# A change to a kernel

A Trainium2 kernel in raw Bass. Each change is traced through the code before it is run; then its result is given, and at the end why.

## The inputs

From the reference program:

~~~python
D_MODEL = 1024
BATCH = 1
SEQ = 256
DEPTH = 2
N_MIXERS = 2
N_MAMBA = (DEPTH + 1) // 2
N_MOBA = DEPTH // 2
SSM_EXPAND = 2
SSM_D_INNER = SSM_EXPAND * D_MODEL
SSM_HEAD_DIM = 64
SSM_HEADS = SSM_D_INNER // SSM_HEAD_DIM
SSM_GROUPS = 8
SSM_HEADS_PER_GROUP = SSM_HEADS // SSM_GROUPS
SSM_STATE = 128
SSM_CONV = 4
SSM_CHUNK = 256
SSM_CONV_DIM = SSM_D_INNER + 2 * SSM_GROUPS * SSM_STATE
SSM_IN_DIM = SSM_D_INNER + SSM_CONV_DIM + SSM_HEADS
ATTN_HEAD_DIM = 64
ATTN_HEADS = D_MODEL // ATTN_HEAD_DIM
MOBA_BLOCK = 256
MOBA_TOPK = 3
MOBA_Q_CHUNK = 16
ALIBI_MAX_BIAS = 8.0
D_FF = 2816
RMS_EPS = 1e-6
N_CONV_LAYERS = (DEPTH + N_MIXERS - 1) // N_MIXERS
N_NSA_LAYERS = DEPTH // N_MIXERS
CONV_WIDTH = 31
N_HEADS = 16
HEAD_DIM = 64
N_KV = 4
GROUP = N_HEADS // N_KV
ROT_DIM = HEAD_DIM // 4
ROPE_THETA = 500000.0
CMP_LEN = 32
CMP_STRIDE = 16
CMP_HIDDEN = 256
SEL_LEN = 64
SEL_TOPK = 16
WINDOW = 512
Q_BLOCK = 128
FFN_CONV_WIDTH = 3
EPS = 1e-6
PROJ_COLS = sum(PROJ_SIZES)
def setup_inputs(seed=0):
    out = dict(first_inputs(seed))
    for name, value in second_inputs(seed + 1).items():
        if name != "x":
            out[name + "_2"] = value
    return out
def setup_inputs(seed=0):
    import zlib
    import numpy as np
    out = dict(_drawn_inputs(seed))
    spreads = {}
    factors = {'ssm_conv_b': 6.036,
     'ssm_d': 4.882,
     'ssm_norm_w': 2.967,
     'conv_b_pw1_2': 3.838,
     'conv_ln_b_2': 4.021,
     'nsa_q_norm_2': 8.0,
     'nsa_kc_norm_2': 8.0,
     'nsa_ks_norm_2': 8.0,
     'nsa_kw_norm_2': 8.0,
     'nsa_pe_k_2': 8.0,
     'ffn_b_dw_2': 4.318}
    for name, (base, spread) in spreads.items():
        noise = np.random.default_rng([zlib.crc32(name.encode()), seed]).standard_normal(out[name].shape)
        drawn = base * np.exp(spread * noise) if base else spread * noise
        out[name] = __import__('jax').numpy.asarray(drawn.astype(out[name].dtype))
    for name, factor in factors.items():
        out[name] = (out[name] * factor).astype(out[name].dtype)
    return out
~~~

## The kernel

This version passes the check below. Parts that the changes do not touch are left out, as marked.

~~~python
from contextlib import ExitStack
import numpy as np
import concourse.bass as bass
from concourse import mybir
F32 = mybir.dt.float32
BF16 = mybir.dt.bfloat16
F32R = mybir.dt.float32r
ALU = mybir.AluOpType
ACT = mybir.ActivationFunctionType
AX_X = mybir.AxisListType.X
P = 128
L = 256
D = 1024
KD = D // P
# ... lines 15 to 17 left out
INNER = 2048
# ... lines 19 to 25 left out
NCMP = 15
# ... lines 27 to 36 left out
AT_SLOT = {}
SLOTS = 0
for _name, _n in LAYERS:
    AT_SLOT[_name] = SLOTS
# ... lines 41 to 52 left out
NSMALL = KD * SH + KD * 48 + 4 * HD
# ... lines 54 to 84 left out
        for half in (0, 8):
# ... lines 86 to 103 left out
def build(nc, x_in, vec_in, small_in, con_in, mod_in, w_in, out):
    with ExitStack() as ctx:
        def sb(name, shape, dt=F32):
            return ctx.enter_context(nc.sbuf_tensor(name, shape, dt))
        def sem(name):
            return ctx.enter_context(nc.semaphore(name))
# ... lines 110 to 114 left out
        small = sb("small", [P, NSMALL])
# ... lines 116 to 119 left out
        X = sb("X", [P, KD, L])
        h_at = nc.sbuf_base
        H = sb("H", [P, KD, L])
        rstd = sb("rstd", [P, 2 * L])
        rtok = sb("rtok", [P, 2])
        modv = sb("modv", [P, 24])
        modsc = sb("modsc", [P, KD])
# ... lines 127 to 146 left out
        H_hi = rounded("H_hi", 10 * L, KD, L)
        H_lo = nc.alloc_sbuf_tensor_at("H_lo", [P, KD, L], F32R, offset=h_at)
# ... lines 149 to 193 left out
        stat = ctx.enter_context(nc.psum_tensor("stat", [P, 512], F32))
# ... lines 195 to 197 left out
        def v1(name, col=0, n=1):
            return vec[:, VEC[name] + col:VEC[name] + col + n]
# ... lines 200 to 202 left out
        vec_landed, con_landed, small_landed, x_landed = (sem(s) for s in (
            "vec_landed", "con_landed", "small_landed", "x_landed"))
# ... lines 205 to 209 left out
        modvec_ready = sem("modvec_ready")
# ... lines 211 to 219 left out
        xn_ready = sem("xn_ready")
        h_ready = sem("h_ready")
# ... lines 222 to 228 left out
        raw_ready = sem("raw_ready")
# ... lines 230 to 250 left out
        v_done = sem("v_done")
# ... lines 252 to 258 left out
        NSA_HEADS = [(j // 4 * 2 + half) * 4 + j % 4 for j in range(KD) for half in (0, 1)]
# ... lines 260 to 271 left out
        def _(sp):
            sp.dma_start(vec[:, :], vec_in).then_inc(vec_landed, 16)
            def load_mod(n, m, wait):
                if wait is not None:
                    sp.wait_ge(mod_used, wait)
                sp.dma_start(mring[:, n % MRING, :, :], mod_in[m]).then_inc(mod_landed[n % MRING], 16)
            for n in range(MRING):
# ... lines 279 to 289 stand in the diff
                    sp.wait_ge(slot_done, (it - 1) * RING + j + 1)
                    sp.dma_start(ring[:, j, :], w_in[it * RING + j]).then_inc(slot_landed[j], 16)
                for j in range(MRING):
                    load_mod(j, it * MRING + (MSLOTS - MRING) + j, it * MRING + (MSLOTS - 2 * MRING) + j + 1)
            with sp.Fori(MIX + 1, SLOTS // RING) as it:
                for j in range(RING):
                    sp.wait_ge(slot_done, (it - 1) * RING + j + 1)
                    sp.dma_start(ring[:, j, :], w_in[it * RING + j]).then_inc(slot_landed[j], 16)
            sp.wait_ge(x_ready, XR["end"])
            sp.dma_start(out, X[:, :, :]).then_inc(out_stored, 16)
            sp.wait_ge(out_stored, 16)
        @block.gpsimd
        def _(pool):
# ... lines 303 to 305 left out
            def fold(m, it):
                n0 = m * MSLOTS
                for i in range(MSLOTS):
# ... lines 309 to 311 left out
                    for e in range(2):
                        k = 2 * kp + e
                        w = mring[:, i % MRING, e, :]
                        if k == 0:
                            order.link(pool.tensor_tensor(dst, w, cact[:, k:k + 1].to_broadcast([P, D]), ALU.mult))
                        else:
                            order.link(pool.tensor_tensor(modprod[:, :], w, cact[:, k:k + 1].to_broadcast([P, D]), ALU.mult))
                            ins = pool.tensor_tensor(dst, dst, modprod[:, :], ALU.add)
# ... lines 320 to 332 left out
        def _(pe):
            state = dict(h=0, free=0, sq=0, mod=0, misc=0, split=0, hid=0, rcp=0)
# ... lines 335 to 338 left out
            def reduce_mod():
                m = state["mod"]
                pe.wait_ge(mod_used, MSLOTS * (m + 1))
                for j in range(24):
                    ins = mm(misc[:, j:j + 1], modacc[:, m % 2, j * P:(j + 1) * P], ones[:, 0:1],
                             start=True, stop=True, skip_group_check=True)
                ins.then_inc(mod_reduced, 1)
                state["mod"] += 1
            def sum_tiles(src, n):
                for m in range(n):
                    state["sq"] += 1
                    pe.wait_ge(sq_ready, state["sq"])
                    for tt in range(2):
                        ins = mm(stat[:, tt:tt + 1], src[:, m, tt * P:(tt + 1) * P], ones[:, 0:1],
                                 start=(m == 0 and tt == 0), stop=(m == n - 1), skip_group_check=True)
                ins.then_inc(stat_ready, 1)
                state["rcp"] += 1
                pe.wait_ge(rcp_ready, state["rcp"])
                for tt in range(2):
# ... lines 358 to 366 stand in the diff
                for k in range(KD):
                    if first:
                        state["h"] += 1
                        pe.wait_ge(h_ready, state["h"])
                    for e in range(2):
                        ins = mm(bank[:, e * L:(e + 1) * L], w[:, k * L + e * P:k * L + (e + 1) * P], src[:, k, :],
                                 start=(k == 0 and e == 0), stop=(k == KD - 1), skip_group_check=True)
                ins.then_inc(slot_done, 1)
            def three(dst, w, cols, x_hi, x_lo, start, stop):
                hi, lo = w_hi[w][:, cols], w_lo[w][:, cols]
# ... lines 377 to 383 stand in the diff
                def gate_up(s, it=0):
                    f = hidden_tile(s)
                    pe.wait_ge(split_ready, s0 + s + 1 + it * 6)
                    if f >= 2:
                        pe.wait_ge(pair_free, f0 + f - 1 + it * 4)
                    for k in range(KD):
                        if s == 0:
                            state["h"] += 1
                            pe.wait_ge(h_ready, state["h"])
                        for e in range(2):
                            ins = three(up[:, f % 2, e * L:(e + 1) * L], s % 3,
                                        slice(k * L + e * P, k * L + (e + 1) * P), H_hi[:, k, :], H_lo[:, k, :],
                                        start=(k == 0 and e == 0), stop=(k == KD - 1))
                    ins.then_inc(slot_done, 1)
                def down(s, p, it=0, last=False):
                    pe.wait_ge(split_ready, s0 + s + 1 + it * 6)
                    pe.wait_ge(hid_ready, f0h + 2 * p + 2 + it * 4)
                    for m in range(KD):
                        for e in range(2):
                            h = (2 * p + e) % 4
                            ins = three(acc_t(m), s % 3, slice((e * KD + m) * P, (e * KD + m + 1) * P),
                                        hid_hi[:, h, :], hid_lo[:, h, :], start=False, stop=False)
                        if last and m % 2 and m < KD - 1:
                            ins.then_inc(down_ready, 1)
                    ins.then_inc(slot_done, 1)
                f0h = state["hid"]
                gate_up(0)
                gate_up(1)
                with pe.Fori(0, ROUNDS) as it:
                    for s in (2, 5):
# ... lines 414 to 419 stand in the diff
                state["split"] += FSLOTS
            def project_out(n0, src):
                for j in range(4):
                    w = landed(n0 + j)
                    for k in range(KD):
                        if j == 0:
                            state["h"] += 1
                            pe.wait_ge(h_ready, state["h"])
# ... lines 428 to 437 left out
            def ssm(n0):
                pe.wait_ge(small_landed, 16)
                wdt = small[:, 0:KD * SH].rearrange("p (k n) -> p k n", k=KD)
                for k in range(KD):
                    state["h"] += 1
                    pe.wait_ge(h_ready, state["h"])
                    ins = mm(misc[0:SH, 0:L], wdt[:, k, :], H[:, k, :], start=(k == 0), stop=(k == KD - 1),
# ... lines 445 to 447 left out
                pair(n0, up[:, 0, :], H)
                pair(n0 + 1, up[:, 1, :], H)
                for n in range(2, RING):
                    pe.wait_ge(pair_free, f0 + n - 1)
                    pair(n0 + n, up[:, n % 2, :], H)
                with pe.Fori(0, 3) as it:
                    for n in range(RING, 2 * RING):
                        pe.wait_ge(pair_free, f0 + n - 1 + it * RING)
                        pair(n0 + n, up[:, n % 2, :], H, it)
# ... lines 457 to 507 left out
                    mm(bc[:, P:L], dta_hi[:, 1, h:h + 1].to_broadcast([P, P]), tri_r[:, L:TRI], start=False,
                       stop=False, skip_group_check=True)
                    mm(bc[:, P:L], dta_lo[:, 1, h:h + 1].to_broadcast([P, P]), tri_r[:, L:TRI], start=False,
                       stop=True, skip_group_check=True).then_inc(bc_ready, 1)
                    if h >= 2:
                        y(h - 2)
# ... lines 514 to 519 stand in the diff
                        if m == 0:
                            state["h"] += 1
                            pe.wait_ge(h_ready, state["h"])
                        ins = mm(acc_t(m), w[:, k * P:(k + 1) * P], Z[:, k, :], start=(k == 0 and m % 2 == 0),
                                 stop=(k == KI - 1), skip_group_check=True)
                    ins.then_inc(slot_done, 1)
            def value_pairs(n0, count):
                for j in range(count):
                    pe.wait_ge(pair_free, state["free"] - 1)
                    w = landed(n0 + j)
                    for k in range(KD):
                        for tt in range(2):
                            ins = mm(up[:, state["free"] % 2, tt * L:(tt + 1) * L], H[:, k, tt * P:(tt + 1) * P],
# ... lines 533 to 536 left out
            def pairs(n0, count):
                for j in range(count):
                    if j >= 2:
                        pe.wait_ge(pair_free, state["free"] - 1)
                    pair(n0 + j, up[:, state["free"] % 2, :], H, first=(j == 0))
                    state["free"] += 1
            def attention(units, base):
                units = list(units)
                n = len(units)
                for u in range(n + 3):
# ... lines 547 to 564 left out
                    if u >= 3:
# ... lines 566 to 568 left out
                        if a["first"] and a["base"] == 0 and a["tile"] >= 2:
                            pe.wait_ge(h_ready, state["h"] + a["tile"] - 1)
                        dst = up[a["base"]:a["base"] + HD, a["tile"] % 2, 0:L]
                        v = a["vcol"]
                        if a["cmp"] is not None and a["first"]:
# ... lines 574 to 576 left out
                        mm(dst, V[:, 0, v:v + HD], PT[:, t % 2, 0:L], start=(a["first"] and a["cmp"] is None),
                           stop=False, skip_group_check=True)
                        mm(dst[:, P:L], V[:, 1, v:v + HD], PT[:, t % 2, L:TRI], start=False, stop=a["last"],
                           skip_group_check=True).then_inc(o_done, 1)
            def moba(n0):
                pairs(n0, 8)
# ... lines 583 to 588 stand in the diff
                sum_tiles_plain(CV)
                sum_tiles(H, KD)
                project_out(n0 + 8, CV)
            def sum_tiles_plain(src):
                for m in range(KD):
                    state["h"] += 1
                    pe.wait_ge(h_ready, state["h"])
                    ins = mm(stat[:, 0:L], ones[:, :], src[:, m, :], start=(m == 0), stop=(m == KD - 1),
# ... lines 597 to 603 left out
            def nsa(n0):
# ... lines 605 to 613 left out
                pe.wait_ge(con_landed, 16)
                wgl = small[:, SMALL["w_gl"]:SMALL["w_gl"] + KD * 48].rearrange("p (k n) -> p k n", k=KD)
                misc_wait()
                for k in range(KD):
                    state["h"] += 1
                    pe.wait_ge(h_ready, state["h"])
                    for tt in range(2):
                        ins = mm(misc[:, tt * 48:(tt + 1) * 48], H[:, k, tt * P:(tt + 1) * P], wgl[:, k, :],
                                 start=(k == 0 and tt == 0), stop=(k == KD - 1), skip_group_check=True)
                misc_step(ins)
                for j in range(8):
                    if j >= 2:
                        pe.wait_ge(pair_free, state["free"] - 1)
                    pair(n0 + j, up[:, state["free"] % 2, :], H)
# ... lines 628 to 631 left out
                for c, (src, second) in enumerate(((KC, "ck2"), (VC, "cv2"))):
# ... lines 633 to 638 left out
                    for m in range(2):
                        w = landed(n0 + 10 + 2 * c + m)
                        for k in range(16):
                            ins = mm(stat[:, 60 * m:60 * m + 60], w[:, k * P:(k + 1) * P], zk[:, k, :],
                                     start=(k == 0 and m == 0), stop=(k == 15), skip_group_check=True)
                        ins.then_inc(slot_done, 1)
                    w2 = small[:, SMALL[second]:SMALL[second] + 2 * HD].rearrange("p (k n) -> p k n", k=2)
                    state["h"] += 1
                    pe.wait_ge(h_ready, state["h"])
# ... lines 648 to 675 left out
                        ins = pe.transpose(up[:, g // 2, ((g % 2) * 2 + tt) * P:((g % 2) * 2 + tt + 1) * P],
                                           pc[:, tt, g * P:(g + 1) * P], ident)
                misc_step(ins)
                misc_wait()
                attention(units_nsa(), UNITS["nsa"])
# ... lines 681 to 708 stand in the diff
            state = dict(x=0, h=0, xn=0, stat=0, free=0, hid=0, silu=0, dwc=0, misc=0, aux_v=0, mod=0)
            order = Chain(act, s_done)
            def root(width):
                state["stat"] += 1
                act.wait_ge(stat_ready, state["stat"])
                act.activation(rtok[:, :], stat[:, 0:2], ACT.Sqrt, scale=1.0 / width,
                               bias=eps[:, 0:1]).then_inc(root_ready, 1)
            def norm(scale, shift=None, mod=False, dest=H, own=False, first=False, parts=False):
                for m in range(KD):
                    if own:
                        act.wait_ge(h_ready, state["h"] - KD + m + 1)
                    elif first:
                        act.wait_ge(x_landed, 16)
                    else:
                        state["x"] += 1
                        act.wait_ge(x_ready, state["x"])
                    act.activation(H[:, m, :], X[:, m, :], ACT.Square).then_inc(sq_ready, 1)
                root(D)
                if mod:
                    state["mod"] += 1
                    act.wait_ge(modvec_ready, state["mod"])
                for m in range(KD):
# ... lines 731 to 740 stand in the diff
                    ins.then_inc(raw_ready if parts else h_ready, 1)
                    state["h"] += 1
            def mod_norm(first=False, parts=False):
                norm(lambda m: modsc[:, m:m + 1], lambda m: modv[:, m:m + 1], mod=True, first=first, parts=parts)
            def high(n0, s, it=0):
# ... lines 746 to 749 left out
                act.activation(w_hi[s % 3][:, :], ring[:, n % RING, :], ACT.Copy).then_inc(hi_ready, 1)
            def ffn(n0, conv=False):
                high(n0, 2)
                def after(s, it):
                    f = hidden_tile(s)
                    if f is not None:
                        a = act_buf[:, f % 2, :]
                        if conv:
                            act.wait_ge(dwc_ready, state["dwc"] + f + 1 + it * 4)
                            act.activation(a, a, ACT.Silu).then_inc(silu_ready, 1)
                        else:
                            act.wait_ge(slot_done, n0 + s + 1 + it * 6)
                            if f >= 2:
                                act.wait_ge(hid_ready, state["hid"] + f - 1 + it * 4)
                            act.activation(a, up[:, f % 2, 0:L], ACT.Silu).then_inc(silu_ready, 1)
                    if s + 3 + 6 * (it if isinstance(it, int) else 0) < FSLOTS:
                        high(n0, s + 3, it)
                    if f is not None:
                        act.wait_ge(pair_free, state["free"] + f + 1 + it * 4)
                        if f >= 2:
                            act.wait_ge(slot_done, n0 + 3 * (f // 2) - 1 + it * 6)
                        act.activation(hid_hi[:, f % 4, :], a, ACT.Copy).then_inc(hid_hi_ready, 1)
                for s in range(2):
                    after(s, 0)
                with act.Fori(0, ROUNDS - 1) as it:
                    for s in range(2, 8):
                        after(s, it)
                for s in range(2, 8):
                    after(s, ROUNDS - 1)
                state["free"] += NF
                state["hid"] += NF
                if conv:
                    state["dwc"] += NF
# ... lines 783 to 785 left out
            def ssm(n0):
                aux_wait()
                act.activation(dts[0:SH, 1, :], dts[0:SH, 1, :], ACT.Exp).then_inc(aux_s, 1)
                act.activation(negA, v1("a_log")[0:SH, :], ACT.Exp).then_inc(aux_s, 1)
                act.wait_ge(aux_s, 2)
                act.activation(dtx[0:SH, 0, :], dts[0:SH, 1, :], ACT.Ln, bias=ones[0:SH, 0:1]).then_inc(aux_s, 1)
                f0 = state["free"]
                with act.Fori(0, 8) as it:
                    for j in range(2):
                        act.wait_ge(pair_free, f0 + 1 + j + it * 2)
                        v = XBC[:, bass.ds(it * 4 + 2 * j, 2), :]
                        act.activation(v, v, ACT.Silu).then_inc(silu_ready, 1)
                with act.Fori(0, 4) as it:
                    for j in range(2):
                        act.wait_ge(slot_done, n0 + 17 + j + it * 2)
                        act.activation(Z[:, bass.ds(it * 4 + 2 * j, 2), :], up[:, j, :].rearrange("p (a t) -> p a t", a=2),
                                       ACT.Silu).then_inc(pair_free, 1)
                state["free"] += 24 + 8
                state["silu"] += 16
                act.wait_ge(misc_used, 1)
                act.activation(tri_r[:, :], cs("tri", 0, TRI), ACT.Copy).then_inc(aux_s, 1)
                def square(m):
                    act.wait_ge(y_free, 0 + m + 1)
                    act.activation(XBC[:, m, :], Z[:, m, :], ACT.Square).then_inc(sq_ready, 1)
                for h in range(SH):
                    act.wait_ge(seg_ready, h + 1)
                    act.activation(Wd[:, h % 4, :], Wd[:, h % 4, :], ACT.Exp).then_inc(exp_ready, 1)
                    if h >= 6 and h % 2 == 0:
                        square((h - 6) // 2)
                for m in range(SH // 2 - 3, SH // 2):
                    square(m)
                root(INNER)
            def attention(units, base):
                units = list(units)
                n = len(units)
                for u in range(n + 2):
                    if u < n:
                        act.wait_ge(max_ready, base["u"] + u + 1)
                        b = u % 3
                        for tt, (c0, c1) in enumerate(((0, P), (P, TRI))):
                            ins = act.activation(Pb[:, b, c0:c1], Pb[:, b, c0:c1], ACT.Exp, bias=nmax[:, b, tt:tt + 1],
                                                 accum_out=psum_[:, b, tt:tt + 1])
                        ins.then_inc(pexp_ready, 1)
                    if u >= 2:
# ... lines 830 to 833 left out
                        act.activation(PT[:, t % 2, :], acc[:, 2 + t % 2, 0:TRI], ACT.Copy).then_inc(pt_ready, 1)
            def evacuate(n, dst, scale=1.0):
                act.wait_ge(slot_done, n + 1)
                act.activation(dst, up[:, state["free"] % 2, :].rearrange("p (a t) -> p a t", a=2), ACT.Copy,
                               scale=scale).then_inc(pair_free, 1)
                state["free"] += 1
            def moba(n0):
                for j in range(4):
                    evacuate(n0 + j, Q[:, 2 * j:2 * j + 2, :], HD ** -0.5)
                for j in range(4):
                    evacuate(n0 + 4 + j, K[:, 2 * j:2 * j + 2, :])
                for j in range(4):
                    evacuate(n0 + 8 + j, V[:, :, j * L:(j + 1) * L])
                attention(units_moba(), UNITS["moba"])
                state["h"] += KD
            def conformer(n0):
                for m in range(KD):
                    act.wait_ge(slot_done, n0 + m + 1)
                    if m >= 2:
                        act.wait_ge(pair_free, state["free"] - 1)
                    act.activation(sgb[:, m % 2, :], up[:, state["free"] % 2, L:2 * L], ACT.Sigmoid,
                                   bias=v1("b_pw1", KD + m)).then_inc(silu_ready, 1)
                    state["free"] += 1
                state["h"] += KD
                state["stat"] += 1
                for m in range(KD):
                    aux_wait()
                    act.activation(H[:, m, :], CV[:, m, :], ACT.Square).then_inc(sq_ready, 1)
                root(D)
                for m in range(KD):
                    state["xn"] += 1
                    act.wait_ge(xn_ready, state["xn"])
                    act.activation(CV[:, m, :], CV[:, m, :], ACT.Silu, scale=v1("ln_g", m),
                                   bias=v1("ln_b", m)).then_inc(h_ready, 1)
                    state["h"] += 1
            def head_root(n):
                state["misc"] += 1
                act.wait_ge(misc_ready, state["misc"])
                act.activation(rstd[:, 0:n], misc[:, 0:n], ACT.Sqrt, scale=1.0 / HD,
                               bias=eps[:, 0:1]).then_inc(root_ready, 1)
            def nsa(n0):
# ... lines 875 to 890 left out
                for c in range(2):
                    state["misc"] += 1
                    act.wait_ge(slot_done, n0 + 12 + 2 * c)
                    if c == 0:
                        act.activation(hidc.rearrange("p m n -> p (m n)"), stat[:, 0:120], ACT.Silu).then_inc(h_ready, 1)
# ... lines 896 to 899 left out
                    else:
                        act.activation(hidc.rearrange("p m n -> p (m n)"), stat[:, 0:120], ACT.Silu).then_inc(aux_s, 1)
# ... lines 902 to 907 left out
            act.activation(cact[:, :], v1("c", 0, KD), ACT.Silu).then_inc(cact_ready, 1)
            act.wait_ge(setup_done, 3)
            def gated_ffn(name, first=False):
                if not first:
                    high(AT_SLOT[name], 0)
                    high(AT_SLOT[name], 1)
                mod_norm(first=first, parts=True)
                if first:
                    high(AT_SLOT[name], 0)
                    high(AT_SLOT[name], 1)
                ffn(AT_SLOT[name])
            def plain_ffn(name, i):
                high(AT_SLOT[name], 0)
                high(AT_SLOT[name], 1)
                norm(lambda m: v1("ffn_g", i * KD + m), parts=True)
                ffn(AT_SLOT[name], conv=True)
            gated_ffn("ffn0", first=True)
            mod_norm()
            ssm(AT_SLOT["ssm"])
# ... lines 927 to 930 left out
            moba(AT_SLOT["moba"])
            gated_ffn("ffn3")
            norm(lambda m: v1("final_g", m), dest=X)
            norm(lambda m: v1("mix_g", m), own=True)
            conformer(AT_SLOT["conf"])
            plain_ffn("cffn0", 0)
            norm(lambda m: v1("mix_g", KD + m))
            nsa(AT_SLOT["nsa"])
            plain_ffn("cffn1", 1)
        @block.vector
        def _(dve):
            state = dict(root=0, free=0, silu=0, misc=0, mod=0, down=0, aux_s=3, split=0, hid=0, raw=0, rcp=0)
            order = Chain(dve, v_done)
            link = order.link
            def low(n0, s, it=0):
                n = n0 + s
                dve.wait_ge(hi_ready, state["split"] + s + 1 + it * 6)
                dve.tensor_tensor(w_lo[s % 3][:, :], ring[:, n % RING, :], w_hi[s % 3][:, :].bitcast(F32),
                                  ALU.subtract).then_inc(split_ready, 1)
            def inverse_root():
                state["root"] += 1
                dve.wait_ge(root_ready, state["root"])
# ... lines 953 to 959 stand in the diff
                    link(dve.tensor_tensor(modv[:, :], misc[:, 0:24], v1("mod_b", mod * 24, 24), ALU.add))
                    link(dve.tensor_scalar(gate[:, :], modv[:, 16:24], half, None, ALU.mult))
# ... lines 962 to 976 stand in the diff
                                                   in1=X[:, m, :], op0=ALU.mult, op1=ALU.add)
                elif how == "bias":
                    ins = dve.scalar_tensor_tensor(out=X[:, m, :], in0=acc_t(m), scalar=v1("b_pw2", m),
                                                   in1=X[:, m, :], op0=ALU.add, op1=ALU.add)
                else:
                    ins = dve.tensor_tensor(X[:, m, :], acc_t(m), X[:, m, :], ALU.add)
                ins.then_inc(x_ready, 1)
            def update_ffn(n0, how, then=None):
                if then is not None:
                    low(then, 0)
                    low(then, 1)
                for m in range(KD):
# ... lines 989 to 991 left out
                    elif m == KD - 2:
# ... lines 993 to 1001 left out
            def ffn(n0, i=None, then=None):
                low(n0, 2)
                links = 0 if i is None else 8
                def after(s, it):
                    f = hidden_tile(s)
                    if f is not None:
                        o, a = act_buf[:, f % 2, :], up[:, f % 2, 0:L]
                        if i is not None:
                            def col(name, c):
                                if f < 2:
                                    return v1(name, c + f)
# ... lines 1013 to 1016 left out
                            w = [col("ffn_dw", (3 * i + j) * NF) for j in range(3)]
                            link(dve.tensor_scalar(o, a, w[2], col("ffn_db", i * NF), ALU.mult, ALU.add))
                            link(dve.scalar_tensor_tensor(out=o[:, 1:L], in0=a[:, 0:L - 1], scalar=w[1],
                                                          in1=o[:, 1:L], op0=ALU.mult, op1=ALU.add))
                            dve.scalar_tensor_tensor(out=o[:, 2:L], in0=a[:, 0:L - 2], scalar=w[0], in1=o[:, 2:L],
                                                     op0=ALU.mult, op1=ALU.add).then_inc(dwc_ready, 1)
                        dve.wait_ge(silu_ready, state["silu"] + f + 1 + it * 4)
                        dve.tensor_tensor(o, o, up[:, f % 2, L:2 * L], ALU.mult).then_inc(pair_free, 1)
                    if s + 3 + 6 * (it if isinstance(it, int) else 0) < FSLOTS:
                        low(n0, s + 3, it)
                    if f is not None:
                        dve.wait_ge(hid_hi_ready, state["hid"] + f + 1 + it * 4)
                        dve.tensor_tensor(hid_lo[:, f % 4, :], o, hid_hi[:, f % 4, :].bitcast(F32),
                                          ALU.subtract).then_inc(hid_ready, 1)
# ... lines 1031 to 1046 left out
                update_ffn(n0, "gate" if i is None else "plain", then)
# ... lines 1048 to 1050 left out
            def ssm(n0):
# ... lines 1052 to 1054 left out
                link(dve.tensor_scalar(v, misc[0:SH, 0:L], v1("dt_bias")[0:SH, :], None, ALU.add))
                dve.scalar_tensor_tensor(out=e, in0=v, scalar=-1.0, in1=v, op0=ALU.mult,
                                         op1=ALU.min).then_inc(aux_v, 1)
                dve.wait_ge(aux_s, 3)
                link(dve.tensor_scalar(u, e, 1.0, -1.0, ALU.add, ALU.add))
                link(dve.tensor_tensor(lnu, lnu, e, ALU.mult))
                link(dve.scalar_tensor_tensor(out=e, in0=u, scalar=0.0, in1=e, op0=ALU.is_equal, op1=ALU.mult))
# ... lines 1062 to 1067 left out
                dve.tensor_scalar(e, dt, negA, None, ALU.mult).then_inc(misc_used, 1)
# ... lines 1069 to 1103 left out
                dve.tensor_tensor(dta_lo[:, :, :], dtT[:, 2:4, :], dta_hi[:, :, :].bitcast(F32),
                                  ALU.subtract).then_inc(dta_ready, 1)
                for j in range(8):
                    dve.wait_ge(xt_ready, j + 1)
                    dve.tensor_tensor(
# ... lines 1109 to 1111 left out
                        ALU.mult).then_inc(pair_free, 1)
                state["free"] += 8
                def weight(h):
# ... lines 1115 to 1117 left out
                    dve.tensor_tensor(Wd[:, h % 4, :], Wd[:, h % 4, :], acc[:, 2 + (h // HPG) % 2, 0:TRI],
                                      ALU.mult).then_inc(w_ready, 1)
                def gated(m):
# ... lines 1121 to 1123 left out
                    dve.tensor_tensor(Z[:, m, :], Z[:, m, :], Yt[:, m % 2, :], ALU.mult).then_inc(y_free, 1)
                for h in range(SH):
# ... lines 1126 to 1130 left out
                    dve.scalar_tensor_tensor(out=Wd[:, h % 4, L:TRI], in0=acc[:, h % 2, P:L],
                                             scalar=acT[:, 1, h:h + 1], in1=cs("mask_sq", L, TRI), op0=ALU.subtract,
                                             op1=ALU.add).then_inc(seg_ready, 1)
# ... lines 1134 to 1141 left out
                for m in range(KI):
                    dve.scalar_tensor_tensor(out=Z[:, m, :], in0=Z[:, m, :], scalar=v1("ssm_norm", m),
                                             in1=stat[:, L:2 * L], op0=ALU.mult, op1=ALU.mult).then_inc(h_ready, 1)
                update_slots(n0 + 24, 1, "gate")
            def attention(units, base):
# ... lines 1147 to 1157 left out
                def take(t):
                    a = units[t]
                    if a["last"] and a["base"] == HD:
                        dve.wait_ge(o_done, base["u"] + t + 1)
                        dve.tensor_copy(O[:, a["tile"], :], up[:, a["tile"] % 2, 0:L]).then_inc(h_ready, 1)
                for u in range(n + 4):
                    if u < n:
# ... lines 1165 to 1168 left out
                        if a["slope"] is not None:
                            dve.scalar_tensor_tensor(out=Pb[:, b, :], in0=cs("dist", 0, TRI), scalar=a["slope"],
                                                     in1=acc[:, u % 2, 0:TRI], op0=ALU.mult,
                                                     op1=ALU.add).then_inc(mask_done, 1)
                        else:
                            dve.tensor_tensor(Pb[:, b, :], acc[:, u % 2, 0:TRI], cs("mask_qk", 0, TRI),
                                              ALU.add).then_inc(mask_done, 1)
# ... lines 1176 to 1183 left out
            def moba(n0):
                state["free"] += 12
                attention(units_moba(), UNITS["moba"])
                update_slots(n0 + 12, 2, "gate")
            def conformer(n0):
                link(dve.memset(UP[:, :, 0:30], 0.0))
                for m in range(KD):
                    state["silu"] += 1
                    dve.wait_ge(silu_ready, state["silu"])
                    dve.scalar_tensor_tensor(out=UP[:, m, 30:30 + L], in0=up[:, state["free"] % 2, 0:L],
                                             scalar=v1("b_pw1", m), in1=sgb[:, m % 2, :], op0=ALU.add,
                                             op1=ALU.mult).then_inc(pair_free, 1)
                    state["free"] += 1
                    dve.wait_ge(pair_free, state["free"])
                    link(dve.tensor_scalar(CV[:, m, :], UP[:, m, 0:L], v1("w_dw", m), v1("b_dw", m), ALU.mult, ALU.add))
                    for tap in range(1, 31):
                        ins = dve.scalar_tensor_tensor(out=CV[:, m, :], in0=UP[:, m, tap:tap + L],
                                                       scalar=v1("w_dw", tap * KD + m), in1=CV[:, m, :], op0=ALU.mult,
                                                       op1=ALU.add)
                        if tap < 30:
                            link(ins)
                        else:
                            ins.then_inc(h_ready, 1)
                state["stat"] = UNITS["stat_at_conf"] + 1
                dve.wait_ge(stat_ready, state["stat"])
                link(dve.tensor_scalar(rstd[:, L:2 * L], stat[:, 0:L], 1.0 / D, None, ALU.mult))
                for m in range(KD):
                    dve.tensor_tensor(CV[:, m, :], CV[:, m, :], rstd[:, L:2 * L], ALU.subtract).then_inc(aux_v, 1)
                inverse_root()
                for m in range(KD):
                    dve.tensor_tensor(CV[:, m, :], CV[:, m, :], stat[:, L:2 * L], ALU.mult).then_inc(xn_ready, 1)
                update_slots(n0 + 8, 2, "bias")
# ... lines 1216 to 1221 left out
            def nsa(n0):
# ... lines 1223 to 1228 left out
                for j in range(6):
# ... lines 1230 to 1239 left out
                    dve.tensor_tensor(dst, dst, rot, ALU.add).then_inc(misc_used, 1)
                state["free"] += 10
                for c, (pe_name, src) in enumerate((("pe_k", KC), ("pe_v", VC))):
# ... lines 1243 to 1260 left out
                    else:
# ... lines 1262 to 1269 left out
                        ins.then_inc(h_ready, 1)
# ... lines 1271 to 1276 left out
                for tt in range(2):
                    add = cs("cmp_add", tt * 32, tt * 32 + NCMP).unsqueeze(1).unsqueeze(1).to_broadcast([P, 2, 4, NCMP])
                    for half in range(2):
                        link(dve.tensor_tensor(
                            p3[:, tt].rearrange("p (a b r) n -> p a b r n", a=2, b=2)[:, :, half, :, 0:NCMP],
                            acc[:, 2 * tt + half, 0:L].rearrange("p (a r n) -> p a r n", a=2, n=32)[:, :, :, 0:NCMP],
                            add, ALU.add))
                    link(dve.tensor_reduce(st32[:, 0, tt * AH:(tt + 1) * AH], p3[:, tt, :, 0:NCMP], AX_X, ALU.max))
                    ins = dve.tensor_tensor(
                        p3[:, tt, :, 0:NCMP], p3[:, tt, :, 0:NCMP],
                        st32[:, 0, tt * AH:(tt + 1) * AH].unsqueeze(2).to_broadcast([P, AH, NCMP]), ALU.subtract)
# ... lines 1288 to 1292 left out
                for tt in range(2):
                    one = cs("cmp_one", tt * 32, tt * 32 + 32).unsqueeze(1).to_broadcast([P, AH, 32])
                    link(dve.tensor_tensor(p3[:, tt], p3[:, tt], one, ALU.mult))
                    link(dve.tensor_reduce(st32[:, 0, tt * AH:(tt + 1) * AH], p3[:, tt], AX_X, ALU.add))
# ... lines 1297 to 1299 left out
                link(dve.tensor_tensor(st32[:, 0, :].rearrange("p (a h) -> p a h", a=2),
                                       st32[:, 0, :].rearrange("p (a h) -> p a h", a=2), g3, ALU.mult))
                for tt in range(2):
                    ins = dve.tensor_tensor(
                        p3[:, tt], p3[:, tt],
                        st32[:, 0, tt * AH:(tt + 1) * AH].unsqueeze(2).to_broadcast([P, AH, 32]), ALU.mult)
# ... lines 1306 to 1316 left out
            for i in range(MSLOTS):
# ... lines 1318 to 1320 left out
                for e in range(2):
                    k = 2 * kp + e
                    w = mring[:, i % MRING, e, :]
                    if k == 0:
                        link(dve.tensor_scalar(dst, w, cact[:, k:k + 1], None, ALU.mult))
                        continue
                    ins = dve.scalar_tensor_tensor(out=dst, in0=w, scalar=cact[:, k:k + 1], in1=dst, op0=ALU.mult,
                                                   op1=ALU.add)
# ... lines 1329 to 1334 left out
            dve.wait_ge(con_landed, 16)
            norm(0, 0.5, parts=True)
            low(0, 0)
            low(0, 1)
            ffn(AT_SLOT["ffn0"])
            norm(1)
            ssm(AT_SLOT["ssm"])
            norm(2, 0.5, parts=True)
            ffn(AT_SLOT["ffn1"], then=AT_SLOT["ffn2"])
            norm(3, 0.5, parts=True)
            ffn(AT_SLOT["ffn2"])
            norm(4)
            moba(AT_SLOT["moba"])
            norm(5, 0.5, parts=True)
            ffn(AT_SLOT["ffn3"])
# ... lines 1350 to 1360 stand in the diff
    "moba": dict(u=0),
    "nsa": dict(u=AH),
    "misc_at_nsa": 3,
    "stat_at_conf": 9,
}
def kernel(x, c, norm_g, mod_w, mod_b, ffn_w_gate, ffn_w_up, ffn_w_down, ssm_w_in, ssm_conv_w, ssm_conv_b,
# ... lines 1367 to 1385 left out
    vecs = dict(c=cols(c), norm_g=cols(norm_g), mod_b=cols(mod_b), conv_w=cols(A(ssm_conv_w)[0, :, 0]),
                conv_b=cols(ssm_conv_b), dt_bias=pad(ssm_dt_bias), a_log=pad(ssm_a_log),
                ssm_d=cols(np.repeat(A(ssm_d)[0], HD)[None]), ssm_norm=cols(ssm_norm_w),
                final_g=cols(A(final_norm_g)[None]), mix_g=cols(mix_norm_g_2), ffn_g=cols(ffn_norm_g_2),
# ... lines 1390 to 1401 left out
    small = np.concatenate([w_in[:, :, INNER + 4096:].reshape(P, -1), nsa_in[:, :, at[7]:].reshape(P, -1),
# ... lines 1403 to 1421 left out
    heads = [(j // 4 * 2 + half) * 4 + j % 4 for j in range(KD) for half in (0, 1)]
    q_cols = np.concatenate([np.arange(h * HD, (h + 1) * HD) for h in heads])
    pw1 = ktiles(conv_w_pw1_2[0])
    stream = {
        "ffn0": swiglu(0, 0),
        "ssm": wide(w_in[:, :, INNER:INNER + 4096]) + wide(w_in[:, :, :INNER]) + wide(ktiles(ssm_w_out[0]), P),
        "ffn1": swiglu(0, 1),
        "ffn2": swiglu(1, 0),
        "moba": wide(ktiles(attn_w_qkv[0])) + wide(ktiles(attn_w_out[0])),
        "ffn3": swiglu(1, 1),
        "conf": both(pw1[:, :, :D], pw1[:, :, D:]) + wide(ktiles(conv_w_pw2_2[0])),
# ... lines 1433 to 1440 left out
    arrays = {"in_x": cols(A(x)[0]).reshape(P, L, KD).transpose(0, 2, 1), "in_vectors": vec, "in_small": small, "in_constants": constants(),
# ... lines 1442 to 1450 left out
~~~

## The check

Each version is built for the chip and then run in the instruction-level simulator with its race detector on. The run must end, and the outputs must be finite and agree with the reference within bounds. A version can fail by a data race, a semaphore race, a deadlock, NaN or inf, wrong values, a read of memory that it has not written, or a refusal by the build. The simulator fills memory that was never written with NaN and refuses most reads of bytes that still belong to an earlier tile. The race detector takes semaphore waits and drains, with what follows from them, as order. Queue order serves between TensorE's matmuls and transposes, except in the row-tile case below; on another engine it does not order a compute instruction's write after an earlier compute instruction's read, whatever the distance. It also counts as data races, when nothing orders them, two engines on one PSUM bank and 32-partition quadrant, reads included; two matmuls from different row tiles of one tiling mode into one bank and quadrant; and two Pool instructions in which different Q7 cores both read or both write the same 16 partitions, the cores being counted from each operand's start partition. A wait on an engine's compute instruction covers its earlier compute instructions. Most reads of SBUF or PSUM bytes last written under another tensor's name are refused, padding included.

## Change 1, to the kernel above

~~~diff
--- before.py
+++ after.py
@@ -279,11 +279,11 @@
                 load_mod(n, n, None)
             sp.dma_start(X[:, :, :], x_in).then_inc(x_landed, 16)
             sp.dma_start(con[:, :], con_in).then_inc(con_landed, 16)
-            sp.dma_start(small[:, :], small_in).then_inc(small_landed, 16)
             for n in range(MRING, MSLOTS):
                 load_mod(n, n, n - MRING + 1)
             for j in range(RING):
                 sp.dma_start(ring[:, j, :], w_in[j]).then_inc(slot_landed[j], 16)
+            sp.dma_start(small[:, :], small_in).then_inc(small_landed, 16)
             MIX = (NMOD - 1) * MSLOTS // MRING
             with sp.Fori(1, MIX + 1) as it:
                 for j in range(RING):
@@ -358,9 +358,7 @@
                     ins = mm(stat[:, L + tt * P:L + (tt + 1) * P], rtok[:, tt:tt + 1].to_broadcast([P, P]), ident,
                              start=(tt == 0), stop=True, skip_group_check=True)
                 ins.then_inc(spread_ready, 1)
-            def norm(mod):
-                if mod:
-                    reduce_mod()
+            def norm():
                 sum_tiles(H, KD)
             def pair(n, bank, src, it=0, first=False, inc=True):
                 w = landed(n, it)
@@ -377,7 +375,7 @@
                 mm(dst, hi, x_hi, start=start, stop=False, skip_group_check=True)
                 mm(dst, hi, x_lo, start=False, stop=False, skip_group_check=True)
                 return mm(dst, lo, x_hi, start=False, stop=stop, skip_group_check=True)
-            def ffn():
+            def ffn(mod_next=False):
                 f0, s0 = state["free"], state["split"]
                 for b in range(4):
                     mm(acc[:, b, :], zeros[:, 0:P], zeros[:, :], start=True, stop=True, skip_group_check=True)
@@ -414,6 +412,8 @@
                         gate_up(s, it)
                         gate_up(s + 1, it)
                         down(s + 2, (s - 2) // 3, it)
+                if mod_next:
+                    reduce_mod()
                 down(FSLOTS - 1, PAIRS - 1, last=True)
                 state["free"] += NF
                 state["hid"] += NF
@@ -514,6 +514,7 @@
                 y(SH - 2)
                 y(SH - 1)
                 sum_tiles(XBC, KI)
+                reduce_mod()
                 for m in range(KD):
                     w = landed(n0 + 24 + m)
                     for k in range(KI):
@@ -583,6 +584,7 @@
                 value_pairs(n0 + 8, 4)
                 pe.wait_ge(pair_free, state["free"])
                 attention(units_moba(), UNITS["moba"])
+                reduce_mod()
                 project_out(n0 + 12, O)
             def conformer(n0):
                 pairs(n0, 8)
@@ -681,28 +683,28 @@
                 project_out(n0 + 14, O)
             pe.wait_ge(setup_done, 3)
             pe.wait_ge(con_landed, 16)
-            norm(True)
+            norm()
+            reduce_mod()
+            ffn(mod_next=True)
+            norm()
+            ssm(AT_SLOT["ssm"])
+            norm()
+            ffn(mod_next=True)
+            norm()
+            ffn(mod_next=True)
+            norm()
+            moba(AT_SLOT["moba"])
+            norm()
             ffn()
-            norm(True)
-            pe.wait_ge(con_landed, 16)
-            ssm(AT_SLOT["ssm"])
-            norm(True)
+            norm()
+            state["h"] += KD
+            norm()
+            conformer(AT_SLOT["conf"])
+            norm()
             ffn()
-            norm(True)
-            ffn()
-            norm(True)
-            moba(AT_SLOT["moba"])
-            norm(True)
-            ffn()
-            norm(False)
-            state["h"] += KD
-            norm(False)
-            conformer(AT_SLOT["conf"])
-            norm(False)
-            ffn()
-            norm(False)
+            norm()
             nsa(AT_SLOT["nsa"])
-            norm(False)
+            norm()
             ffn()
         @block.scalar
         def _(act):
@@ -731,10 +733,10 @@
                     state["xn"] += 1
                     act.wait_ge(xn_ready, state["xn"])
                     if parts and shift is None:
-                        act.activation(H_hi[:, m, :], H[:, m, :], ACT.Copy, scale=scale(m))
+                        ins = act.activation(H_hi[:, m, :], H[:, m, :], ACT.Copy)
                     elif parts:
-                        act.activation(H_hi[:, m, :], H[:, m, :], ACT.Identity, scale=scale(m), bias=shift(m))
-                    if shift is None:
+                        ins = act.activation(H_hi[:, m, :], H[:, m, :], ACT.Identity, bias=shift(m))
+                    elif shift is None:
                         ins = act.activation(dest[:, m, :], H[:, m, :], ACT.Copy, scale=scale(m))
                     else:
                         ins = act.activation(dest[:, m, :], H[:, m, :], ACT.Identity, scale=scale(m), bias=shift(m))
@@ -953,7 +955,9 @@
                 dve.reciprocal(rtok[:, :], rtok[:, :]).then_inc(rcp_ready, 1)
                 state["rcp"] += 1
                 dve.wait_ge(spread_ready, state["rcp"])
-            def norm(mod=None, half=1.0, parts=False):
+            def norm(mod=None, half=1.0, parts=False, gain=None, col=0):
+                if mod == 0:
+                    inverse_root()
                 if mod is not None:
                     state["mod"] += 1
                     dve.wait_ge(mod_reduced, state["mod"])
@@ -962,15 +966,29 @@
                     dve.scalar_tensor_tensor(out=modsc[:, :], in0=modv[:, 8:16], scalar=1.0,
                                              in1=v1("norm_g", mod * KD, KD), op0=ALU.add,
                                              op1=ALU.mult).then_inc(modvec_ready, 1)
-                inverse_root()
+                if mod != 0:
+                    inverse_root()
+                if not parts:
+                    for m in range(KD):
+                        dve.tensor_tensor(H[:, m, :], X[:, m, :], stat[:, L:2 * L], ALU.mult).then_inc(xn_ready, 1)
+                    return
+                def scaled(m):
+                    sc = v1(gain, col + m) if gain else modsc[:, m:m + 1]
+                    dve.scalar_tensor_tensor(out=H[:, m, :], in0=X[:, m, :], scalar=sc, in1=stat[:, L:2 * L],
+                                             op0=ALU.mult, op1=ALU.mult).then_inc(xn_ready, 1)
+                scaled(0)
+                scaled(1)
                 for m in range(KD):
-                    dve.tensor_tensor(H[:, m, :], X[:, m, :], stat[:, L:2 * L], ALU.mult).then_inc(xn_ready, 1)
-                if parts:
-                    for m in range(KD):
-                        state["raw"] += 1
-                        dve.wait_ge(raw_ready, state["raw"])
-                        dve.tensor_tensor(H_lo[:, m, :], H[:, m, :], H_hi[:, m, :].bitcast(F32),
-                                          ALU.subtract).then_inc(h_ready, 1)
+                    state["raw"] += 1
+                    dve.wait_ge(raw_ready, state["raw"])
+                    if gain:
+                        ins = dve.tensor_tensor(H_lo[:, m, :], H[:, m, :], H_hi[:, m, :].bitcast(F32), ALU.subtract)
+                    else:
+                        ins = dve.scalar_tensor_tensor(out=H_lo[:, m, :], in0=H[:, m, :], scalar=modv[:, m:m + 1],
+                                                       in1=H_hi[:, m, :].bitcast(F32), op0=ALU.add, op1=ALU.subtract)
+                    ins.then_inc(h_ready, 1)
+                    if m + 2 < KD:
+                        scaled(m + 2)
             def update(m, how):
                 if how == "gate":
                     ins = dve.scalar_tensor_tensor(out=X[:, m, :], in0=acc_t(m), scalar=gate[:, m:m + 1],
@@ -1350,11 +1368,11 @@
             norm()
             norm()
             conformer(AT_SLOT["conf"])
-            norm(parts=True)
+            norm(parts=True, gain="ffn_g")
             ffn(AT_SLOT["cffn0"], i=0)
             norm()
             nsa(AT_SLOT["nsa"])
-            norm(parts=True)
+            norm(parts=True, gain="ffn_g", col=KD)
             ffn(AT_SLOT["cffn1"], i=1)
 XR = {"end": 10 * KD}
 UNITS = {
~~~

### Trace

1. The diff, in order.
 - SP: the `small` load moves behind the mod loads and the first `RING` weight loads (`small_landed`).
 - PE `norm()`: loses `reduce_mod()`, which writes `misc[:, 0:24]` and increments `mod_reduced`.
 - PE `ffn(mod_next)`: `reduce_mod()` before the last `down`.
 - PE `ssm` and `moba`: `reduce_mod()` before the output projection.
 - PE main list: the first norm is followed by `reduce_mod()`, and one repeated `con_landed` wait goes.
 - ACT `norm`: with `parts`, only `H_hi` is written, without scale, and that instruction now carries `raw_ready`.
 - DVE `norm`: for `mod == 0`, `inverse_root()` comes first. With `parts`, `scaled(m)` multiplies by `modsc` or a gain, and `H_lo` is made from `H`, `modv` and `H_hi`, interleaved.
 - DVE main list: `gain="ffn_g"`, once with `col=KD`.

2. `small` load. Could a reader run before it lands? `ssm` on PE starts with `pe.wait_ge(small_landed, 16)`, and `nsa` comes later on the same queue. The mod loads now in front of it wait only on `mod_used` for mod 0, whose folds need nothing from `small`. The dropped `con_landed` wait repeats one that PE passes before its first norm. Both close.

3. Could an earlier `reduce_mod` deadlock with SP? The ssm loop shape (n up to `RING`, then `Fori(0, 3)` over `RING` more, 24 slots in all) gives RING = 6. MSLOTS follows from 8 k tiles in pairs over 3072 columns: 4 * 3 = 12. MRING is not printed. SP issues the last mod load of m in iteration `it = 12m/MRING`, after `slot_done` reaches 6·it = 72m/MRING. The old code reduced mod 1 after 33 slots, so MRING = 2 (36 needed) is ruled out; with MRING = 3 the needs are 24, 48, 72, 96, 120.
 The FFN has 22 hidden tiles, 11 pairs, 33 slots, so the layer starts are ssm 33, ffn1 65, ffn2 98, moba 131. The new reductions stand after slots 32, 57, 97, 130 and 143. Each exceeds its need, and a larger MRING lowers the needs. Pool's folds are only helped by an earlier reduction. No cycle shows.

4. Does the earlier reduction overwrite `misc` while something reads it? In `ffn`, DVE's previous read of `misc[:, 0:24]` precedes its `h_ready` increments, and `gate_up(0)` waits for those. In `ssm`, `reduce_mod()` follows `sum_tiles(XBC, KI)`, which waits on `rcp_ready`; that DVE reciprocal comes after all of DVE's dt work. In `moba` the last printed reader of `misc` is `norm(4)`, and its `xn_ready` leads to ACT's `h_ready`, which PE waits for in `pairs`. Next, does ssm's `misc[0:SH, 0:L]` hit the mod 1 sums before DVE reads them? PE waits `h_ready` first; ACT gives it after DVE's `xn_ready`, which follows the `misc` read. Closed.

5. `gate` and `modv` are rewritten by DVE in the next norm. `link(dve.tensor_tensor(modv...))` is awaited before `gate` is written, and a wait on that instruction covers the earlier updates that read `gate`. The new DVE reads of `modv` in `H_lo` end in `h_ready`; PE consumes it in `gate_up`, and the later `slot_done`/`silu_ready` waits on DVE cover them. Closed.

6. ACT and DVE handshake under `parts`. DVE gives xn 1 and 2 (m = 0, 1), then waits raw 1. ACT waits xn 1, reads H tile 0, writes `H_hi` tile 0, gives raw 1. DVE writes `H_lo` tile 0, then `scaled(2)`. In the middle, m = 4 waits raw 5, for which xn 5 was given after m = 2. At m = 6 and 7, `m + 2 < KD` is false and the eight xn counts are all given. No cycle.
 `H_lo` lies at `h_at`, on H itself: tile m of H is read by ACT before raw m+1, and DVE replaces it element by element in place. DVE's own read of H tile m follows the wait on ACT, which waited on `xn_ready`, so that read is ordered. H tile m is last written under the name H before both reads. The sum H + shift − H_hi is the old low part. Values close.

7. With gain, `v1("ffn_g", col + m)` takes columns 0..7 and then 8..15, matching ACT's `i * KD + m`. ACT's former scale is now in H, so `H_hi` holds the scaled value. No double scale remains, because the non-`parts` branches are behind `elif`/`else`.

8. `modsc` now has a DVE reader: `sc = ... modsc[:, m:m + 1]` in `scaled`. Formerly only ACT read it, behind `modvec_ready`. Is DVE's own write complete before DVE's read?
 For mod 1 to 5 the order is: `modsc` write, then `inverse_root()`. There the reciprocal gives `rcp_ready`, PE waits for it and spreads, and DVE waits `spread_ready`. The reciprocal is behind the `modsc` write, so that wait covers it. Closed for these.

9. For mod 0, `norm(0, 0.5, parts=True)`, the sequence on DVE is: `inverse_root()` with its `spread_ready` wait; `dve.wait_ge(mod_reduced, 1)`; linked `modv`; linked `gate`; then `dve.scalar_tensor_tensor(out=modsc[:, :], ...).then_inc(modvec_ready, 1)`, not linked. `if mod != 0` skips the second `inverse_root()`, `if not parts` is skipped, and `scaled(0)` reads `modsc[:, 0:1]` as its per-partition scalar. Does any wait stand between? The first DVE wait after the write is `dve.wait_ge(raw_ready, 1)`, which comes after `scaled(0)` and `scaled(1)`. `modvec_ready` is waited on by ACT only. Both instructions run on one engine, one directly behind the other.
 The Trainium skill's VectorE page says the flush between Vector instructions does not make a same-engine read-after-write safe, and that a one-column statistic used as the next op's scalar was read stale in every trial. The check takes only waits and drains as order outside TensorE. `conformer` likewise waits on its own `pair_free` before reading `UP`. This pair has no order: a race on `modsc`.

10. Remaining place: `stat[:, L:2*L]` is read by DVE throughout the interleaved loop. PE next writes `stat` in the following norm, after `h_ready` and the whole FFN, and ACT's read of `stat[:, 0:2]` came before `root_ready`. No bank conflict.

11. Weighing: the slot counts, `misc` use, handshake and aliasing close. One fault remains, certain on every schedule and met in the first norm: DVE writes `modsc` and reads it in the next instruction with no wait, only for mod 0. The forecast is a data race on SBUF at `scaled(0)`.

Verdict before the run: it fails with a data race (chance of passing: 4 in 100).

### Result

The version failed with a data race.

~~~text
RaceCondition: Single-core race (core 0)
READ(modsc) without proper synchronization with prior op WRITE(modsc) which is DVE instruction #31, but this READ is only synchronized with DVE instructions through #30.
Prior Instruction I-8515 : DVE TensorScalarPtr wait:S[v_done]>=14 out=[dt.float32@modsc_set:[[8, 128], [1, 8]]] in=[dt.float32@modv_set+8:[[24, 128], [1, 8]], 1, dt.float32@vec_set+8:[[942, 128], [1, 8]]] op0=AluOpType.add reverse0=False op1=AluOpType.mult reverse1=False apply_transpose=False is_tensor_scalar_addr=False is_scalar_tensor_tensor=True is_tensor_tensor_scan=False negate_second_output=False  update:S[modvec_ready]++1
Current Instruction I-8516 : DVE TensorScalarPtr out=[dt.float32@H_set:[[2048, 128], [1, 256]]] in=[dt.float32@X_set:[[2048, 128], [1, 256]], dt.float32@modsc_set:[[8, 128], [1, 1]], dt.float32@stat_set+256:[[512, 128], [1, 256]]] op0=AluOpType.mult reverse0=False op1=AluOpType.mult reverse1=False apply_transpose=False is_tensor_scalar_addr=False is_scalar_tensor_tensor=True is_tensor_tensor_scan=False negate_second_output=False  update:S[xn_ready]++1
~~~

## Trying a fix

Step 9 found this fault: I-8515, DVE #31, writes modsc and increments modvec_ready; I-8516 is scaled(0), synchronized only through #30, the linked gate write. The repair must supply a DVE wait on modvec_ready before the first scaled read.

~~~diff
--- before.py
+++ after.py
@@ -977,4 +977,6 @@
                     dve.scalar_tensor_tensor(out=H[:, m, :], in0=X[:, m, :], scalar=sc, in1=stat[:, L:2 * L],
                                              op0=ALU.mult, op1=ALU.mult).then_inc(xn_ready, 1)
+                if mod is not None:
+                    dve.wait_ge(modvec_ready, state["mod"])
                 scaled(0)
                 scaled(1)
~~~

The modsc write increments modvec_ready once per modulated norm, and state["mod"] has just been raised to that count, so the wait covers the write. It stands behind the increment on the same queue and needs no other engine, so it adds no cycle. The same modv columns are already covered by the linked gate write. What remains is the risk of a second fault in the earlier reductions or the H_lo interleaving, which the first norm hid. Chance of passing: 85 in 100.

The patched version passed the check.

The pass confirms that the wait orders the `modsc` write before `scaled(0)`; the patched version was not run on a chip. The patch cures the fault and keeps the whole change. Only mod 0 needs the wait. For mods 2, 3 and 5 it repeats order that `spread_ready` already gives, and mods 1 and 4 return before it. DVE gives up only going from that write to `scaled(0)` without a wait. The printed code shows no other place to mend. The try said that the repair must be a wait on `modvec_ready`; that is too strict, since a drain would give the order too.

## Why change 1 failed

The stated check decides the case: outside TensorE, waits and drains give order, and queue order alone does not. Before change 1 only ACT read `modsc`, after `act.wait_ge(modvec_ready, ...)`, while DVE's norm read `X` and `stat`.

A chip is exposed too (not run here). The Trainium skill's VectorE page states generally that the flush after a Vector instruction does not make a same-engine read-after-write safe, though this writer differs from the `tensor_reduce` that was measured there.

The trace in hindsight. Step 9 decided it, and the run of change 1 met the fault where that step placed it. Recounted from the printed loops, the slot starts 33, 65, 98 and 131 and the reductions after 32, 57, 97, 130 and 143 agree. Step 3 rested on inference, because `RING`, `MRING` and part of the fold code are left out, and step 4 spoke of printed `misc` readers. The patched version passed with everything else in change 1 kept, so in the simulator the doubts about deadlock, `misc`, the overlap of H and `H_lo`, and `stat` are settled. That pass settles nothing about a chip.

To carry over. When a change makes an engine other than TensorE read a tile that it wrote itself and that formerly only another engine read, look for a wait or a drain between write and read on every branch, above all the branch where a block containing the incidental wait is moved earlier.
